# A change to a kernel

A Trainium2 kernel in raw Bass. Each change is traced through the code before it is run; then its result is given, and at the end why.

## The inputs

From the reference program:

~~~python
D_MODEL = 2048
BATCH = 1
SEQ = 256
DEPTH = 2
GRID_W = 64
HEAD_DIM = 128
A_HEADS = 8
A_KV_HEADS = 2
B_HEADS = 4
B_Q_LORA = 512
B_KV_LORA = 256
B_NOPE = 128
B_ROPE = 64
B_V = 128
C_HEADS = 4
WIN_ROWS = 8
WIN_COLS = 16
D_MIX = A_HEADS * HEAD_DIM + B_HEADS * B_V + C_HEADS * HEAD_DIM
Q_BLOCK = 128
ROPE_THETA = 10000.0
NORM_EPS = 1e-6
IN_SPLITS = (
    A_HEADS * HEAD_DIM,
    A_KV_HEADS * HEAD_DIM,
    A_KV_HEADS * HEAD_DIM,
    A_HEADS * HEAD_DIM,
    B_Q_LORA,
    B_KV_LORA,
    B_ROPE,
    B_HEADS * B_V,
    C_HEADS * HEAD_DIM,
    C_HEADS * HEAD_DIM,
    C_HEADS * HEAD_DIM,
    C_HEADS * HEAD_DIM,
)
D_IN = sum(IN_SPLITS)
DEPTH_2 = 1
MIX_WIDTH = D_MODEL
NSA_HEAD_DIM = 64
NSA_HEADS = (MIX_WIDTH // 2) // NSA_HEAD_DIM
NSA_KV_HEADS = max(1, NSA_HEADS // 4)
NSA_GROUP = NSA_HEADS // NSA_KV_HEADS
NSA_WIDTH = NSA_HEADS * NSA_HEAD_DIM
NSA_KV_WIDTH = NSA_KV_HEADS * NSA_HEAD_DIM
CMP_LEN = 32
CMP_STRIDE = 16
CMP_HIDDEN = 128
EPS = 1e-6
def setup_inputs(seed=0):
    out = dict(first_inputs(seed))
    for name, value in second_inputs(seed + 1).items():
        if name != "x":
            out[name + "_2"] = value
    return out
def setup_inputs(seed=0):
    import zlib
    import numpy as np
    out = dict(_drawn_inputs(seed))
    spreads = {}
    factors = {'b_q_norm': 2.673,
     'b_ada_2': 7.85,
     'g_norm_mix_2': 8.0,
     'g_norm_ffn_2': 26.553,
     'g_norm_final_2': 8.058,
     'cmp_pe_k_2': 8.0,
     'cmp_pe_v_2': 43.693,
     'cmp_k_w1_2': 3.299,
     'cmp_k_w2_2': 3.147,
     'g_nsa_out_2': 64.0,
     'g_ret_out_2': 8.0,
     'peer_u_2': 2.669}
    for name, (base, spread) in spreads.items():
        noise = np.random.default_rng([zlib.crc32(name.encode()), seed]).standard_normal(out[name].shape)
        drawn = base * np.exp(spread * noise) if base else spread * noise
        out[name] = __import__('jax').numpy.asarray(drawn.astype(out[name].dtype))
    for name, factor in factors.items():
        out[name] = (out[name] * factor).astype(out[name].dtype)
    return out
~~~

## The kernel

This version passes the check below. Parts that the changes do not touch are left out, as marked.

~~~python
from contextlib import ExitStack
import numpy as np
import concourse.bass as bass
from concourse import mybir
P = 128
F32 = mybir.dt.float32
F32R = mybir.dt.float32r
F16 = mybir.dt.float16
U32 = mybir.dt.uint32
ALU = mybir.AluOpType
ACT = mybir.ActivationFunctionType
AX = mybir.AxisListType.X
SEQ, DM = 256, 2048
T = SEQ // P
KD = DM // P
LAYERS = 2
HD = 128
# ... lines 18 to 20 left out
NSA_HEADS, NSA_D = 16, 64
CMP_LEN, CMP_STRIDE = 32, 16
NCMP = (SEQ - CMP_LEN) // CMP_STRIDE + 1
RET_HEADS = 8
PEER_HEADS, KEYS, TOPK = 8, 128, 16
PAIRS = PEER_HEADS * TOPK
MODS = 6
R = 4
UNIT = 2048
TM_G, FM_G, LAT_G, WO_G = 6, 6, 1, 4
LAYER_G = TM_G + FM_G + LAT_G + WO_G
# ... lines 32 to 39 left out
PART = KEYS // PARTS
PART_G = PART // R
EXPERT_ORDER = ("U0", "U1", "V0", "U2", "V1", "U3", "V2", "V3")
G_OF = {name: G_EXP + i * PART_G for i, name in enumerate(EXPERT_ORDER)}
# ... lines 44 to 47 left out
BATCH = 8
# ... lines 49 to 62 left out
A_Q, A_K, A_V, B_CQ, C_V, B_CKV, B_KR, TM_W = 0, 1024, 1280, 1536, 2048, 2560, 2816, 3072
# ... lines 64 to 66 left out
T_BANKS = (4, 5, 6, 7, 2, 3, 4, 5)
TM2_BANKS = (4, 5, 6, 2, 4, 5, 6, 2)
WQ_BANKS = (4, 5, 6, 7, 0, 1, 2, 3)
EARLY = (8, 13)
TM_END = B_KR + 64 - (TM_G - 1) * 512
GATE_CHUNKS = 16
C_Q, C_K, FM_C = 16, 20, 24
# ... lines 74 to 119 left out
        self.eng, self.sem, self.base, self.n = eng, sem, 0, 0
# ... lines 121 to 130 left out
ACTS = WL + 2 * UNIT
# ... lines 132 to 134 left out
def block(nc, stream, ada, cond, small, const1, const2, decays, keys, nbr_bias, g_post, g_final, x, out):
    ctx = ExitStack()
    def sb(name, shape, dt=F32):
        return ctx.enter_context(nc.sbuf_tensor(name, shape, dt))
    def sem(name):
        return ctx.enter_context(nc.semaphore(name))
    with ctx:
        X = sb("X", [P, T, DM])
# ... lines 143 to 147 left out
        gsc = sb("gsc", [P, 2, KD])
# ... lines 149 to 169 left out
        ps = ctx.enter_context(nc.psum_tensor("ps", [P, 8, 512], F32))
        def area(at, *dims, buf=BIG):
            n = int(np.prod(dims))
            v = buf[:, at:at + n]
            if len(dims) == 1:
                return v
            names = "abcd"[:len(dims)]
            spec = "p (" + " ".join(names) + ") -> p " + " ".join(names)
            return v.rearrange(spec, **dict(zip(names, dims)))
# ... lines 179 to 181 left out
        ident, one, power = small_of("ident"), small_of("one"), small_of("pow")
        g_pre = small_of("g_pre", 4, KD)
        g_cq, g_ckv = small_of("b_qn", 2, 4), small_of("b_kvn", 2, 2)
        Xn = area(ACTS, T, DM)
# ... lines 186 to 188 left out
        PT = area(ACTS, T, TM_W)
        PF = area(ACTS + 6144, FM_C, SEQ)
        OT = PF[:, 0:KD, :]
        ROT, C1 = ACTS + 12288, ACTS + 14848
# ... lines 193 to 198 stand in the diff
        qn_heads, qp_heads = [q.rearrange("p t (h q) -> p t h q", h=2) for q in (qnT, qpT)]
        knT, kpT = area(WL + 2048, 4, SEQ), area(WL + 3072, SEQ)
        prob = [area(HH + 1024 * i, 2, T, SEQ) for i in range(2)]
# ... lines 202 to 259 left out
        ss2, rstd2 = stat[:, 0:2], stat[:, 2:4]
# ... lines 261 to 278 left out
        unit_done = sem("unit_done")
# ... lines 280 to 282 left out
        x_load = [sem(f"x_load{j}") for j in range(3)]
# ... lines 284 to 286 left out
        x_done, xb_done, xg_done, grow_done = sem("x_done"), sem("xb_done"), sem("xg_done"), sem("grow_done")
        gg_done, xg_sum = sem("gg_done"), sem("xg_sum")
        ysq_done, ylast_sq, yg_done = sem("ysq_done"), sem("ylast_sq"), sem("yg_done")
        tm_free, fm_free = sem("tm_free"), sem("fm_free")
        half_done, shaped, act_passed = sem("half_done"), sem("shaped"), sem("act_passed")
        sq_done, prs_done, xn_done = sem("sq_done"), sem("prs_done"), sem("xn_done")
        ht_full, ht_act, ht_dve = sem("ht_full"), sem("ht_act"), sem("ht_dve")
        mod_sum, mod_done = sem("mod_sum"), sem("mod_done")
        dve_step, pool_step = sem("dve_step"), sem("pool_step")
# ... lines 296 to 298 left out
        qpt_full, qpt_done = sem("qpt_full"), sem("qpt_done")
        s_full, nb_done, exp_done, p_ready = sem("s_full"), sem("nb_done"), sem("exp_done"), sem("p_ready")
# ... lines 301 to 306 stand in the diff
        gsc_done, kz_done, cin_done = sem("gsc_done"), sem("kz_done"), sem("cin_done")
        hid_done, kc_full, kc_done = sem("hid_done"), sem("kc_full"), sem("kc_done")
# ... lines 309 to 334 left out
        TM_N = TM_G + WO_G
# ... lines 336 to 339 left out
        N_U = N_WQ + WQ_G * R
# ... lines 341 to 343 left out
        def _(sp):
            sp.dma_start(ring[:, 0, :], stream[0]).then_inc(w_ready[0], 16)
            sp.dma_start(SM[:, :], small).then_inc(small_ready, 16)
            sp.dma_start(X[:, 0, :], x[0, 0:P, :]).then_inc(x_load[0], 16)
            for half in range(2):
                cols = slice(half * (DM // 2), (half + 1) * (DM // 2))
                sp.dma_start(X[:, 1, cols], x[0, P:2 * P, cols]).then_inc(x_load[1 + half], 16)
# ... lines 351 to 359 left out
            for g in (G_CMP + 1, G_CMP + 2):
                for s in range(R):
                    if s < 2:
                        sp.wait_ge(lo_done, g * R + (s + 1 - R))
                    else:
                        sp.wait_ge(unit_done, g * R + (s + 1 - R))
# ... lines 366 to 376 left out
            sp.wait_ge(unit_done, G_OF["V3"] * R)
            sp.dma_start(gfin, g_final).then_inc(gfin_ready, 16)
            for j in range(4):
# ... lines 380 to 382 left out
                sp.dma_start(out[0, t * P:(t + 1) * P, cols], X[:, t, cols]).then_inc(out_done, 16)
            sp.wait_ge(out_done, 16 * 4)
        @blk.tensor
        def _(pe):
            mm = pe.matmul
            def unit(g, s):
                pe.wait_ge(w_ready[s], 16 * (g + 1))
            def settle():
                pe.sem_inc(pe_passed, 1)
            def keep_awake(n, bank):
                for _ in range(n):
                    mm(ps[:, bank, 0:P], ident, ident, start=True, stop=True)
# ... lines 395 to 410 left out
            def rows_group(g, n, pair, cols=512, use=None, layer=None, after_first=None, place=(0, 1, 2, 3), begun=0, rest=(), between=None):
                if not begun:
                    pe.wait_ge(tm_free, n + 1)
                for s in range(R):
                    if s == 1:
                        for norm, part in rest:
                            transposed(norm, part)
                    if between is not None and s:
                        between(s)
                    if s or not begun:
                        if use is not None:
                            operand_part(use, s)
                        if layer is not None:
                            norm_part(layer, s)
                        split(g, s)
                    rows_slice(g, s, pair, cols, place, 0 if s else begun, 24).then_inc(unit_done, 1)
                    if after_first is not None and s == 0:
                        after_first()
            def up(g, c, n, use=None, halves=None, free=1):
                pe.wait_ge(fm_free, n + free)
# ... lines 431 to 445 left out
                for k in range(KD):
                    if halves is not None and k == KD // 2:
                        split(g, c)
                        settle()
                    last = mm(ps[:, 4 + c, 0:SEQ], wl[:, c % 2, k * P:(k + 1) * P], hh[:, k, :], start=False,
                              stop=(k == KD - 1), skip_group_check=True)
                last.then_inc(unit_done, 1)
            def prenorm(i, banks):
                for b in range(8):
                    if b % 2 == 0:
                        pe.wait_ge(xn_done, i * 8 + (b + 2))
                    for kk in range(2):
                        k = 2 * b + kk
                        for t in range(T):
                            last = pe.transpose(ps[:, banks[b], kk * SEQ + t * P:kk * SEQ + (t + 1) * P],
                                                Xn[:, t, k * P:(k + 1) * P], ident)
                    last.then_inc(ht_full, 1)
            def transposed(i, part, banks=T_BANKS):
                pe.wait_ge(xn_done, i * 8 + 2 * (part + 1))
                for b in (2 * part, 2 * part + 1):
                    for kk in range(2):
# ... lines 467 to 482 stand in the diff
                pe.wait_ge(qk_ready, 2 * (l + 1))
                for b in range(5):
                    if b == 4:
                        pe.wait_ge(fm_free, (l + 1) * FM_C + R)
                    for half in range(2):
                        for t in range(T):
                            at = (2 * b + half) * HD
                            last = pe.transpose(ps[:, b, half * SEQ + t * P:half * SEQ + (t + 1) * P],
                                                PT[:, t, at:at + HD], ident)
# ... lines 492 to 500 left out
                def scores(j):
                    i, pair = j // 2, 2 * (j % 2)
# ... lines 503 to 527 left out
                last.then_inc(unit_done, 1)
# ... lines 529 to 533 left out
                last.then_inc(unit_done, 1)
# ... lines 535 to 545 left out
                last.then_inc(unit_done, 1)
# ... lines 547 to 554 left out
                last.then_inc(unit_done, 1)
# ... lines 556 to 565 left out
                for j in range(ROUNDS):
                    i, pair, buf = j // 2, 2 * (j % 2), j % 2
# ... lines 568 to 574 left out
                    if j == ROUNDS - 2:
                        pe.wait_ge(tm_free, l * TM_N + (TM_G + 1))
# ... lines 577 to 584 left out
                            pe.wait_ge(qpt_done, l + 1)
                            settle()
                        scores(j + 2)
# ... lines 588 to 593 stand in the diff
                    for hh2 in range(2):
                        h = pair + hh2
                        for kt in range(T):
                            v = (PT[:, kt, A_V + i * HD:A_V + (i + 1) * HD] if i < 2 else
                                 vB[:, kt, h * HD:(h + 1) * HD] if i == 2 else
                                 PT[:, kt, C_V + h * HD:C_V + (h + 1) * HD])
                            last = mm(ps[:, 6 + buf, hh2 * SEQ:(hh2 + 1) * SEQ], v, probT[buf][:, hh2, kt, :],
                                      start=(kt == 0), stop=(kt == 1))
# ... lines 602 to 608 stand in the diff
                for k in range(4 * part, 4 * part + 4):
                    for t in range(T):
                        last = mm(ps[:, 3 + 4 * t, 0:NGATE], hT[:, k, t * P:(t + 1) * P],
                                  c2("w_gate", KD, NGATE)[:, k, :], start=(k == 0), stop=(k == KD - 1))
                if part == 3:
                    last.then_inc(gates_full, 1)
            def between_first(s):
                if s < 3:
                    transposed(LAYERS, s + 1, TM2_BANKS)
                gates(s)
            transposed(LAYERS, 0, TM2_BANKS)
            transposed(LAYERS, 1, TM2_BANKS)
            pe.wait_ge(c2_ready, 16)
            gates(0)
            for i in range(TM2_G):
                if i == 1:
                    pe.wait_ge(gw_done, 1)
                rows_group(G_TM2 + i, N_TM2 + i, i % 2, use=None if i else LAYERS, between=None if i else between_first)
            def compress(w):
                pe.wait_ge(cin_done, w + 1)
                for u in range(2):
                    unit(G_CMP + w, 2 + u)
                    for j in range(16):
                        last = mm(ps[:, w, 0:4 * NCMP], ring[:, 2 + u, j * P:(j + 1) * P],
                                  cmp_in[w][:, :, 16 * u + j, :], start=(u == 0 and j == 0), stop=(u == 1 and j == 15))
                    last.then_inc(unit_done, 1)
            def compressed_keys():
                pe.wait_ge(hid_done, 1)
                mm(ps[:, 2, 0:4 * NCMP], c2("w2k"), hid[:, 0:4 * NCMP], start=True, stop=True).then_inc(kc_full, 1)
# ... lines 638 to 711 left out
            pe.wait_ge(fm_free, N_WQ + R - 1)
            for i in range(8):
# ... lines 714 to 734 left out
                else:
                    pe.wait_ge(fm_free, N_WQ + R)
# ... lines 737 to 752 left out
            def nsa_rows(c):
                for t in range(T):
                    src = onsa[:, t * NSA_HEADS + 2 * c:t * NSA_HEADS + 2 * c + 2, :].rearrange("p a b -> p (a b)")
# ... lines 756 to 881 left out
            def down_half_last(g, c, p):
                split(g, c)
                for t in range(T):
# ... lines 885 to 891 left out
                    last.then_inc(unit_done if t else half_ready, 1)
            def down_half_unit(g, c, p, first, free=None):
                split(g, c)
                for i2 in range(2):
                    for t in range(T):
                        if t and not i2 and free is not None:
                            pe.wait_ge(fm_free, free)
# ... lines 899 to 904 left out
                last.then_inc(unit_done, 1)
            def down_halves(q):
                pe.wait_ge(g_used, (q + 1) * PART)
                for p in range(2):
# ... lines 909 to 911 left out
                    def slots(i, first=False, end=False):
                        for c in range(R):
# ... lines 914 to 917 left out
                            if begins and c == 1:
                                pe.wait_ge(fm_free, N_U + PARTS * PART + R)
# ... lines 920 to 936 left out
            pe.wait_ge(fm_free, N_WQ + WQ_G * R - 1 + R)
            pe.wait_ge(keys_ready, 16)
            key_scores(0, 0, 12)
            pe.wait_ge(fm_free, N_U + R)
# ... lines 941 to 962 left out
        def _(act):
            def f(o, i, func, **kw):
                return nc.scalar.activation(o, i, func, **kw)
            def square_sums():
                act.wait_ge(x_load[0], 16)
                f(Xn[:, 0, :], X[:, 0, :], ACT.Square, accum_out=ss2[:, 0:1]).then_inc(sq_done, 1)
                for half in range(2):
                    act.wait_ge(x_load[1 + half], 16)
                    cols = slice(half * (DM // 2), (half + 1) * (DM // 2))
                    f(Xn[:, 1, cols], X[:, 1, cols], ACT.Square, accum_out=xs[:, half:half + 1]).then_inc(sq_done, 1)
            def prenorm(i, use, scale, shift, banks, weights=None):
                for part in range(4):
# ... lines 975 to 985 left out
                    f(hh[:, 4 * part:4 * part + 4, :], hT[:, 4 * part:4 * part + 4, :], ACT.Copy).then_inc(hh_done, 1)
            def quarters(src):
                return [src[:, 4 * part:4 * part + 4, :] for part in range(4)]
            def high_operand(parts):
                for part in range(4):
                    f(hh[:, 4 * part:4 * part + 4, :], parts[part], ACT.Copy).then_inc(hh_done, 1)
            def high(g, c, free=False, cols=512, after=None):
                act.wait_ge(w_ready[c], 16 * (g + 1))
                if not free:
                    act.wait_ge(unit_done, g * R + (c - 1) if after is None else after)
                return f(blocks(wh[:, c % 2, :], cols), blocks(ring[:, c, :], cols), ACT.Copy)
            def next_high_halves(g, c):
                g, c = g + (c + 1) // R, (c + 1) % R
                act.wait_ge(unit_done, g * R + (c - 1))
                for half, signal in ((0, hi_half), (1, hi_done)):
                    cols = slice(half * (UNIT // 2), (half + 1) * (UNIT // 2))
                    if half == 0:
                        act.wait_ge(w_ready[c], 16 * (g + 1))
# ... lines 1004 to 1009 stand in the diff
                rows_out(dst, g, col, pair, cols)
            def rows_out(dst, g, col, pair, cols=512):
                act.wait_ge(unit_done, g * R + R)
                f(dst[:, :, bass.ds(col, cols)], ps[:, 2 * pair:2 * pair + 2, 0:cols], ACT.Copy).then_inc(tm_free, 1)
# ... lines 1014 to 1021 stand in the diff
            square_sums()
            for l in range(LAYERS):
                if l:
                    next_high(l * LAYER_G, 0, True)
                for b in range(8):
                    if b == 2 and l == 0:
                        next_high(l * LAYER_G, 0, True)
                    if b == 6:
                        next_high(l * LAYER_G, 1)
                    act.wait_ge(ht_full, l * 8 + (b + 1))
                    for k in (2 * b, 2 * b + 1):
                        ins = f(hh[:, k, :], ps[:, T_BANKS[b], (k % 2) * SEQ:(k % 2 + 1) * SEQ], ACT.Copy, scale=gcol[:, k:k + 1])
                    ins.then_inc(nh_done, 1)
                if l == 0:
                    act.wait_ge(cond_ready, 16)
# ... lines 1037 to 1054 stand in the diff
                    act.wait_ge(tr_full, 8 * l + (b + 1))
                    f(qkT[:, 2 * b:2 * b + 2, :], ps[:, b, :], ACT.Copy).then_inc(tr_done, 1)
                def exps(j):
                    i, buf = j // 2, j % 2
                    act.wait_ge(nb_done, ROUNDS * l + (j + 1))
                    scale = {0: HD ** -0.5, 1: HD ** -0.5, 2: (HD + 64) ** -0.5, 3: 1.0}[i]
                    for h in range(2):
                        for t in range(T):
                            o = prob[buf][:, h, t, :]
                            src = o if i == 3 else ps[:, 2 * buf + h, t * SEQ:(t + 1) * SEQ]
                            last = f(o, src, ACT.Exp, scale=scale, bias=nb[:, buf, 2 * h + t:2 * h + t + 1],
                                     accum_out=rs[:, buf, 2 * h + t:2 * h + t + 1])
                    last.then_inc(exp_done, 1)
                def transposed_out(j):
                    act.wait_ge(t_full, ROUNDS * l + (j + 1))
                    f(probT[j % 2], ps[:, 4:6, :], ACT.Copy).then_inc(pt_done, 1)
# ... lines 1071 to 1073 left out
                act.wait_ge(unit_done, gl * R + 1)
                f(qnT, ps[:, 4:6, :], ACT.Copy).then_inc(lat_done, 1)
                act.wait_ge(unit_done, gl * R + 3)
                f(knT, ps[:, 4:6, :], ACT.Copy).then_inc(lat_done, 1)
                act.wait_ge(unit_done, gl * R + 4)
                f(vB, ps[:, 6:8, :], ACT.Copy).then_inc(lat_done, 1)
                act.sem_inc(hi_done, R)
                gw0 = l * LAYER_G + (TM_G + FM_G + LAT_G)
                def high_heads(part):
                    at = 4 * PLACE[part]
                    f(hh[:, at:at + 4, :], OT[:, 4 * part:4 * part + 4, :], ACT.Copy).then_inc(hh_done, 1)
                for j in range(ROUNDS):
                    if j == 2:
                        high(gw0, 0).then_inc(hi_done, 1)
                    if j < ROUNDS - 2:
# ... lines 1089 to 1092 left out
                        if j == 2:
                            act.wait_ge(o_done, ROUNDS * l + 2)
                            act.sem_inc(act_passed, 1)
# ... lines 1096 to 1100 left out
                act.sem_inc(act_passed, 1)
                high_heads(1)
                act.wait_ge(t_full, ROUNDS * (l + 1))
                f(probT[1], ps[:, 4:6, :], ACT.Copy).then_inc(pt_done, 1)
# ... lines 1105 to 1108 left out
                for i in range(WO_G):
                    g = l * LAYER_G + (TM_G + FM_G + LAT_G + i)
                    for c in range(R):
                        if i or c:
                            next_high(g, c)
                        if i and c == 0:
                            act.wait_ge(tm_free, l * TM_N + (TM_G + i + 2))
# ... lines 1116 to 1128 left out
                act.wait_ge(unit_done, g * R + R)
                for t in range(T):
                    if t:
                        act.wait_ge(yg_done, 5 * l + 4)
                    f(lsquares[:, t, 0:512], ps[:, 2 + t, :], ACT.Square,
                      accum_out=ypart[:, t, WO_G - 1:WO_G]).then_inc(tm_free if t else ylast_sq, 1)
# ... lines 1135 to 1156 left out
            def chunk_high(chunk):
                g, c = fm2_unit(chunk)
                late = chunk - CMP_CHUNK
                high(g, c, after=(g - 1) * R + (c + 1) if 2 <= late < 6 else None).then_inc(hi_done, 3 if late in (1, 3) else 1)
            for j in range(FM2_C):
# ... lines 1162 to 1165 left out
                if j == CMP_CHUNK + 2:
                    act.wait_ge(unit_done, G_CMP * R + R)
                    f(hid[:, 0:4 * NCMP], ps[:, 0, 0:4 * NCMP], ACT.Gelu_apprx_tanh).then_inc(hid_done, 1)
                elif j == CMP_CHUNK + 4:
                    act.wait_ge(unit_done, (G_CMP + 1) * R + R)
# ... lines 1171 to 1212 left out
            def nsa_chunks(first):
                for c in range(first, first + 4):
                    act.wait_ge(ot_full, c // 2 + 1)
                    f(OT2[0][:, c, :], ps[:, 2 + (c // 2) % 2, (c % 2) * SEQ:(c % 2 + 1) * SEQ], ACT.Copy,
                      scale=c2("g_nsa")[:, c:c + 1]).then_inc(ot_done, 1)
# ... lines 1218 to 1263 left out
            def high_v(g, c, q):
                high(g, c)
                chunk = (g - G_OF[f"V{q}"]) * R + c
# ... lines 1267 to 1289 left out
            def up_quarter(q):
                g0, dst = G_OF[f"U{q}"], act_e[q % 2]
# ... lines 1292 to 1296 left out
                g, chunk, n0 = g0 + PART_G - 1, PART - R, N_U + q * PART
# ... lines 1298 to 1395 left out
        def _(pool):
# ... lines 1397 to 1423 left out
            for j in range(3):
                pool.wait_ge(x_load[j], 16)
# ... lines 1426 to 1438 left out
            for l in range(LAYERS):
# ... lines 1440 to 1446 left out
                pool.wait_ge(unit_done, l * (LAYER_G * R) + (TM_G + FM_G) * R)
                pool.sem_inc(pool_passed, 1)
# ... lines 1449 to 1452 left out
                pl.tensor_tensor(nb8, nb8, c1("nbr")[:, None, :].to_broadcast([P, 8, SEQ]), ALU.add).then_inc(bias_masked, 1)
                modulation(l_att + ADA_ATT // 2, 2)
                pool.wait_ge(o_done, ROUNDS * (l + 1))
                pool.sem_inc(pool_passed, 1)
# ... lines 1457 to 1467 left out
                pool.wait_ge(tm_free, l * TM_N + (TM_N + 2))
                pool.sem_inc(pool_passed, 1)
# ... lines 1470 to 1473 left out
                pool.sem_inc(pool_passed, 1)
                steps(pl.tensor_scalar(xsum3, xgpart[:, :, 3], 2.0 / DM, 0.0, ALU.mult, ALU.add))
                pool.wait_ge(gg_done, 8 * l + 8)
                pool.sem_inc(pool_passed, 1)
# ... lines 1478 to 1491 left out
                pl.tensor_tensor(rstd2, ms2, power[:, 0:T], ALU.pow).then_inc(prs_done, 1)
            pool.wait_ge(x_done, T * (LAYERS + 1))
# ... lines 1494 to 1497 left out
            pool.wait_ge(unit_done, G_FM2 * R + 1)
# ... lines 1499 to 1504 left out
            pool.wait_ge(unit_done, G_WO2 * R)
# ... lines 1506 to 1518 left out
            pool.sem_inc(pool_passed, 1)
# ... lines 1520 to 1533 left out
            for p in range(4):
                cols = slice(p * 512, (p + 1) * 512)
                pool.wait_ge(y_weighted, p + 1)
                pl.tensor_tensor(X[:, 0, cols], X[:, 0, cols], ysum[1][:, 0, cols], ALU.add).then_inc(x_first, 1)
            for t in range(T):
                col = slice(t, t + 1)
# ... lines 1540 to 1547 left out
                pool.sem_inc(pool_passed, 1)
                steps(pl.tensor_scalar(ms2[:, col], ypart[:, t, 3:4], 1.0 / DM, ss2[:, col], ALU.mult, ALU.add))
                steps.done()
                pl.tensor_tensor(rstd2[:, col], ms2[:, col], power[:, 0:1], ALU.pow).then_inc(frs_done, 1)
        @blk.vector
        def _(dve):
# ... lines 1554 to 1556 left out
            def normed(block):
                cols = slice(block * 512, (block + 1) * 512)
                for t in range(T):
                    ts(Xn[:, t, cols], X[:, t, cols], rstd2[:, t:t + 1], None, ALU.mult).then_inc(xn_done, 1)
            def x_block(l, block):
# ... lines 1562 to 1573 stand in the diff
                if weights is None:
                    for block in range(4):
                        normed(block)
                else:
                    for block in range(2):
                        next_block(LAYERS - 1, block)
                def shifted(part):
                    b = 2 * part
                    dve.wait_ge(ht_full, 8 * i + (b + 1))
                    for kk in range(2):
                        k = 2 * b + kk
                        o, src = hT[:, k, :], ps[:, banks[b], kk * SEQ:(kk + 1) * SEQ]
                        ts(o, src, scale(k), shift(k), ALU.mult, ALU.add).then_inc(ht_dve, 1)
# ... lines 1587 to 1600 left out
                dve.sem_inc(dve_passed, 1)
            def quarters(src):
                return [src[:, 4 * part:4 * part + 4, :] for part in range(4)]
            def low_part(src, use, part, at=None):
# ... lines 1605 to 1607 left out
                tt(hl[:, k, :], src, hh[:, k, :].bitcast(F32), ALU.subtract).then_inc(hl_done, 1)
            def low_operand(parts, use):
# ... lines 1610 to 1612 left out
                dve.sem_inc(dve_passed, 1)
# ... lines 1614 to 1616 left out
                          ALU.subtract)
            def next_low(g, c, cols=512):
                low(g + (c + 1) // R, (c + 1) % R, cols).then_inc(lo_done, 1)
# ... lines 1620 to 1625 stand in the diff
                w = aring[:, h, :]
                stt(w, w, 1.0, crow[:, h, :], ALU.mult, ALU.mult,
                    accum_out=mod_parts[:, bass.ds(first * 2 + j, 1)]).then_inc(a_used, 1)
            def take_modulation(part):
                first, end = MOD_CUTS[part], MOD_CUTS[part + 1]
                cols = slice(first, end)
                pair = mod_parts[:, 2 * first:2 * end].rearrange("p (a b) -> p a b", b=2)
                dve.wait_ge(a_used, 2 * end + 2)
                tt(mod[:, cols], pair[:, :, 0], pair[:, :, 1], ALU.add).then_inc(mod_sum, 1)
                dve.wait_ge(mod_sum, part + 1)
                tt(mod[:, cols], mod[:, cols], small_of("b_ada")[:, cols], ALU.add).then_inc(mod_done, 1)
            def swapped(src, tmp, sin, heads, half):
# ... lines 1638 to 1640 left out
                for s in range(2):
                    st(tt(split(tmp)[:, :, :, s, :], split(src)[:, :, :, 1 - s, :],
                          s5[:, None, :, s, :].to_broadcast([P, heads, 2, half]), ALU.mult))
                st.done()
            def rotate(dst, src, tmp, cos, sin, heads, half):
                swapped(src, tmp, sin, heads, half)
                st(tt(dst, src, cos[:, None, :].to_broadcast([P, heads, cos.shape[-1]]), ALU.mult))
                st.done()
                return tt(dst, dst, tmp, ALU.add)
            low(0, 0).then_inc(lo_done, 1)
            dve.wait_ge(small_ready, 16)
            for j in range(3):
                dve.wait_ge(x_load[j], 16)
# ... lines 1654 to 1660 stand in the diff
                st(v.tensor_copy(glat[:, 4:6], g_ckv[:, l, :]))
                st.done()
            def scales(a, j):
                stt(gsc[:, a, :], mod[:, j * KD:(j + 1) * KD], 1.0, g_pre[:, LAYERS + a, :], ALU.add, ALU.mult).then_inc(gsc_done, 1)
# ... lines 1665 to 1691 stand in the diff
                dve.sem_inc(dve_passed, 1)
                dve.wait_ge(c_ready, 1)
                dve.wait_ge(c1_ready, 16)
                l_ada = l * (ADA_LAYER // 2)
                for j in range((TM_G - 2) * R):
                    if j > 1:
# ... lines 1698 to 1703 stand in the diff
                def head_squares(t):
                    sq = (rot1, rot2)[t]
                    qk = PT[:, t, 0:QK_HEADS * HD].rearrange("p (h d) -> p h d", d=HD)
                    st(tt(sq, qk, qk, ALU.mult))
                    cq = PT[:, t, B_CQ:B_CQ + 512]
                    st(stt(junk[t], cq, 1.0, cq, ALU.mult, ALU.mult, accum_out=ssq[:, 20 + t:21 + t]))
                    st.done()
                def sums_of(t):
                    sq = (rot1, rot2)[t]
                    ckv = PT[:, t, B_CKV:B_CKV + 256]
# ... lines 1714 to 1730 left out
                def gains():
                    st(tt(rot1[:, 0:8], rot1[:, 0:8], g_qk[:, l, 0, :].unsqueeze(1).to_broadcast([P, 8, HD]), ALU.mult))
                    st(tt(rot1[:, 8:10], rot1[:, 8:10], g_qk[:, l, 1, :].unsqueeze(1).to_broadcast([P, 2, HD]), ALU.mult))
# ... lines 1734 to 1736 left out
                def turn(t):
                    st(tt(heads_of(t), rot1, c1("cos", T, HD)[:, t, None, :].to_broadcast([P, QK_HEADS, HD]), ALU.mult))
                    st.done()
                    tt(heads_of(t), heads_of(t), rot2, ALU.add).then_inc(qk_ready, 1)
                    dve.wait_ge(qk_ready, l * 2 + (t + 1))
                for j in range(FM_G * R):
# ... lines 1743 to 1749 stand in the diff
                    elif j == 2:
                        sums_of(0)
                    elif j == 3:
                        head_squares(1)
                    elif j == 4:
                        sums_of(1)
                        dve.sem_inc(qss_done, 1)
# ... lines 1757 to 1770 left out
                        latents()
                    elif j == 10:
# ... lines 1773 to 1779 stand in the diff
                for k in range(6):
                    dve.wait_ge(tr_full, 8 * l + (6 + k // 2))
# ... lines 1782 to 1784 left out
                def maxima(j):
                    i, buf = j // 2, j % 2
                    dve.wait_ge(s_full, ROUNDS * l + (j + 1))
                    pair = ps[:, 2 * buf:2 * buf + 2, :]
                    src = pair.rearrange("p h (t k) -> p (h t) k", t=T)
                    scale = {0: HD ** -0.5, 1: HD ** -0.5, 2: (HD + 64) ** -0.5, 3: 1.0}[i]
                    if i == 3:
# ... lines 1792 to 1796 left out
                        src = prob[buf].rearrange("p h t k -> p (h t) k")
                    st(v.tensor_reduce(mx[:, buf, 0:4], src, AX, ALU.max))
                    st.done()
                    ts(nb[:, buf, 0:4], mx[:, buf, 0:4], -scale, None, ALU.mult).then_inc(nb_done, 1)
                def low_heads(part):
                    low_part(OT[:, 4 * part:4 * part + 4, :], l, part, PLACE[part])
                def normalise(j):
# ... lines 1804 to 1808 left out
                    tt(p4, p4, rinv[:, buf, 0:4].unsqueeze(2).to_broadcast([P, 4, SEQ]), ALU.mult).then_inc(p_ready, 1)
# ... lines 1810 to 1815 left out
                dve.wait_ge(unit_done, gl * R + 2)
# ... lines 1817 to 1829 left out
                dve.wait_ge(unit_done, gl * R + R)
                dve.sem_inc(lo_done, R)
                dve.wait_ge(shaped, (l + 1) * GATE_CHUNKS)
                g0 = l * LAYER_G + (TM_G + FM_G + LAT_G)
                for j in range(ROUNDS):
# ... lines 1835 to 1850 left out
                    tt(OT[:, heads, :].rearrange("p h k -> p (h k)"), ps[:, 6 + j % 2, :],
                       PF[:, heads, :].rearrange("p h k -> p (h k)"), ALU.mult).then_inc(o_done, 1)
# ... lines 1853 to 1857 left out
                dve.sem_inc(dve_passed, 1)
# ... lines 1859 to 1864 left out
                for j in range(WO_G * R):
# ... lines 1866 to 1876 left out
                    if i and c == 1:
# ... lines 1878 to 1881 left out
                        tt(Y[:, :, w], Y[:, :, w], gpost[:, w].unsqueeze(1).to_broadcast([P, T, 512]), ALU.mult).then_inc(yg_done, 1)
# ... lines 1883 to 1887 left out
                dve.wait_ge(unit_done, (g0 + WO_G) * R)
# ... lines 1889 to 1895 left out
                dve.sem_inc(dve_passed, 1)
# ... lines 1897 to 1919 left out
            def blocks_of(w, half, gp):
                chunk, rows = (KC, VC)[w], slice(half * 64, half * 64 + 64)
                for a in range(2):
                    src = PF2[rows, chunk + gp, :].rearrange("p (n b) -> p b n", b=16)[:, :, a:a + NCMP]
# ... lines 1924 to 1990 left out
            def padded_keys(br):
                if br == 0:
                    dve.wait_ge(zeroed, 4)
                chunk = (KS, KW)[br]
# ... lines 1995 to 2058 left out
            def normed_retention(i):
                dve.wait_ge(rrs_done, i + 1)
                for t in range(T):
                    src = ps[:, 4 + 2 * i:6 + 2 * i, :].rearrange("p b (r t e) -> p t b r e", r=2, t=T)[:, t]
# ... lines 2063 to 2137 left out
            def low_v(g, c, q):
                low(g, c)
                chunk = (g - G_OF[f"V{q}"]) * R + c
# ... lines 2141 to 2150 left out
            summed = [0]
# ... lines 2152 to 2180 left out
            for t in range(T):
# ... lines 2182 to 2201 left out
                for s in range(2):
                    for part in range(2):
                        picks, heads = slice(part * PAIRS // 2, (part + 1) * PAIRS // 2), slice(part * 4, part * 4 + 4)
                        shape = [P, PAIRS // 2, TOPK]
# ... lines 2206 to 2263 left out
            def gate_sum(n, bank, b):
                dve.wait_ge(g_full, n + 1)
                src = ps[:, bank:bank + 2, :].rearrange("p k c -> p (k c)").rearrange("p (t s i) -> p i t s", t=BATCH, s=4)
# ... lines 2267 to 2280 left out
            def gate_slots(q, g, i, begins=False, pieces=None):
                dst = act_e[(q + 1) % 2]
# ... lines 2283 to 2360 left out
            def up_quarter(q):
# ... lines 2362 to 2377 left out
                dst, chunk = act_e[q % 2], PART - R
# ... lines 2379 to 2466 left out
def col(vec):
# ... lines 2468 to 2598 left out
~~~

## The check

Each version is built for the chip and then run in the instruction-level simulator with its race detector on. The run must end, and the outputs must be finite and agree with the reference within bounds. A version can fail by a data race, a semaphore race, a deadlock, NaN or inf, wrong values, a read of memory that it has not written, or a refusal by the build. The simulator fills memory that was never written with NaN and refuses most reads of bytes that still belong to an earlier tile.

## Change 1, to the kernel above

~~~diff
--- before.py
+++ after.py
@@ -193,6 +193,7 @@
         rot1, rot2 = area(ROT, QK_HEADS, HD), area(ROT + 1280, QK_HEADS, HD)
         junk = [area(ROT + 1280, 512), area(ROT, 512)]
         krot = area(0, 2, T, 64)
+        rrow = area(256 + DM, SEQ)
         qkT = area(WH, QK_HEADS, SEQ)
         cqT, ckvT = area(WH + 2560, 4, SEQ), area(WH + 3584, 2, SEQ)
         qnT, qpT, vB = PT[:, :, 512:1024], PT[:, :, B_CQ:B_CQ + 512], PT[:, :, 0:512]
@@ -301,6 +302,7 @@
         t_full, pt_done, pv_full, o_done = sem("t_full"), sem("pt_done"), sem("pv_full"), sem("o_done")
         s_masked = sem("s_masked")
         yrs_done = sem("yrs_done")
+        rrow_full, rrow_done, fm_scaled = sem("rrow_full"), sem("rrow_done"), sem("fm_scaled")
         pe_passed, pool_passed, dve_passed = sem("pe_passed"), sem("pool_passed"), sem("dve_passed")
         decay_ready = [sem("decay_ready0"), sem("decay_ready1")]
         c2_ready, zeroed, gates_full, gw_done = sem("c2_ready"), sem("zeroed"), sem("gates_full"), sem("gw_done")
@@ -467,16 +469,25 @@
                         k = 2 * b + kk
                         for t in range(T):
                             last = pe.transpose(ps[:, banks[b], kk * SEQ + t * P:kk * SEQ + (t + 1) * P],
-                                                Xn[:, t, k * P:(k + 1) * P], ident)
+                                                X[:, t, k * P:(k + 1) * P], ident)
                     last.then_inc(ht_full, 1)
+            def root_row(l):
+                pe.wait_ge(prs_done, l + 1)
+                for t in range(T):
+                    last = mm(ps[:, 7, t * P:(t + 1) * P], rstd2[:, t:t + 1].to_broadcast([P, P]), ident, start=True, stop=True)
+                last.then_inc(rrow_full, 1)
             pe.wait_ge(small_ready, 16)
+            for j in range(3):
+                pe.wait_ge(x_load[j], 16)
             with pe.Fori(0, LAYERS) as l:
-                for part in range(3):
+                for part in range(2):
                     transposed(l, part)
                 for i in range(TM_G - 2):
-                    rows_group(l * LAYER_G + i, l * TM_N + i, i % 2, layer=None if i else l, rest=() if i else ((l, 3),))
+                    rows_group(l * LAYER_G + i, l * TM_N + i, i % 2, layer=None if i else l, rest=() if i else ((l, 2), (l, 3)))
+                root_row(l)
                 for p, cols in ((0, 512), (1, TM_END)):
                     rows_group(l * LAYER_G + (TM_G - 2 + p), l * TM_N + (TM_G - 2 + p), p, cols)
+                pe.wait_ge(rrow_done, l + 1)
                 with pe.Fori(0, FM_G) as i:
                     for c in range(R):
                         up(l * LAYER_G + i + TM_G, c, l * FM_C + i * R + c)
@@ -588,6 +599,7 @@
                     pe.wait_ge(pt_done, ROUNDS * l + (j + 1))
                     if j == 0:
                         pe.wait_ge(lat_done, 3 * l + 3)
+                        pe.wait_ge(fm_scaled, (l + 1) * FM_C)
                         settle()
                     if j >= 2:
                         pe.wait_ge(o_done, ROUNDS * l + (j - 1))
@@ -602,7 +614,8 @@
                     last.then_inc(pv_full, 1)
                 for i in range(WO_G):
                     rows_group(gw + i, l * TM_N + (TM_G + i), i % 2, use=None if i else l, place=PLACE, begun=0 if i else EARLY[1])
-                keep_awake(40, 7)
+                keep_awake(20, 7)
+            keep_awake(20, 7)
             def gates(part):
                 pe.wait_ge(hh_done, LAYERS * 4 + (part + 1))
                 settle()
@@ -1004,6 +1017,15 @@
                     f(wh[:, c % 2, cols], ring[:, c, cols], ACT.Copy).then_inc(signal, 1)
             def next_high(g, c, free=False, cols=512):
                 high(g + (c + 1) // R, (c + 1) % R, free, cols).then_inc(hi_done, 1)
+            def rooted_slots(g, col, pair, cols=512, after=512):
+                for c in range(R):
+                    next_high(g, c, False, cols if c < R - 1 else after)
+                rooted_out(g, col, pair, cols)
+            def rooted_out(g, col, pair, cols=512):
+                act.wait_ge(unit_done, g * R + R)
+                for t in range(T):
+                    last = f(PT[:, t, col:col + cols], ps[:, 2 * pair + t, 0:cols], ACT.Copy, scale=rstd2[:, t:t + 1])
+                last.then_inc(tm_free, 1)
             def rows_slots(dst, g, col, pair, free=False, cols=512, after=512):
                 for c in range(R):
                     next_high(g, c, free and c == 0, cols if c < R - 1 else after)
@@ -1014,8 +1036,11 @@
             def half_out(dst, g, c, chunk):
                 act.wait_ge(unit_done, g * R + (c + 1))
                 f(dst[:, chunk, :], ps[:, 4 + c, SEQ:2 * SEQ], ACT.Copy).then_inc(half_done, 1)
-            def shape(dst, n, chunk, func):
-                act.wait_ge(fm_free, n + (R + 1))
+            def shape(dst, n, chunk, func, summed=None):
+                if summed is None:
+                    act.wait_ge(fm_free, n + (R + 1))
+                else:
+                    act.wait_ge(summed, n + 1)
                 act.sem_inc(act_passed, 1)
                 f(dst[:, chunk, :], dst[:, chunk, :], func).then_inc(shaped, 1)
             high(0, 0, True).then_inc(hi_done, 1)
@@ -1037,18 +1062,19 @@
                     f(crow, crow, ACT.Silu).then_inc(c_ready, 1)
                 for c in range(2, R):
                     next_high(l * LAYER_G, c)
-                rows_out(PT, l * LAYER_G, 0, 0)
+                act.wait_ge(prs_done, l + 1)
+                rooted_out(l * LAYER_G, 0, 0)
                 for i in range(1, TM_G - 2):
-                    rows_slots(PT, l * LAYER_G + i, i * 512, i % 2)
+                    rooted_slots(l * LAYER_G + i, i * 512, i % 2)
                 g = l * LAYER_G + (TM_G - 2)
-                rows_slots(PT, g, (TM_G - 2) * 512, 0, after=TM_END)
-                rows_slots(PT, g + 1, (TM_G - 1) * 512, 1, cols=TM_END)
+                rooted_slots(g, (TM_G - 2) * 512, 0, after=TM_END)
+                rooted_slots(g + 1, (TM_G - 1) * 512, 1, cols=TM_END)
                 for j in range(FM_C - 1):
                     next_high(l * LAYER_G + (TM_G + j // R), j % R)
                     if j:
                         half_out(PF, l * LAYER_G + (TM_G + (j - 1) // R), (j - 1) % R, j - 1)
                     if 2 <= j < GATE_CHUNKS + 2:
-                        shape(PF, l * FM_C + (j - 2), j - 2, ACT.Silu)
+                        shape(PF, l * FM_C + (j - 2), j - 2, ACT.Silu, fm_scaled)
                 for j in (FM_C - 2, FM_C - 1):
                     half_out(PF, l * LAYER_G + (TM_G + j // R), j % R, j)
                 for b in range(0, 5, 2):
@@ -1562,12 +1588,12 @@
                 w = slice(block * 512, (block + 1) * 512)
                 for t in range(T):
                     stt(X[:, t, w], Y[:, t, w], yr[:, t:t + 1], X[:, t, w], ALU.mult, ALU.add).then_inc(
-                        x_done if block == 3 else xb_done, 1)
+                        xn_done if l + 1 < LAYERS else x_done if block == 3 else xb_done, 1)
             def next_block(l, block):
                 if block == 3:
                     dve.wait_ge(x_done, T * (l + 2))
                 else:
-                    dve.wait_ge(xb_done, 6 * l + 2 * (block + 1))
+                    dve.wait_ge(xb_done, 2 * (block + 1))
                 normed(block)
             def prenorm(i, use, scale, shift, banks, weights=None):
                 dve.wait_ge(prs_done, i + 1)
@@ -1620,6 +1646,10 @@
             def column_sum(dst, n, c, chunk):
                 dve.wait_ge(half_done, n + 1)
                 tt(dst[:, chunk, :], dst[:, chunk, :], ps[:, 4 + c, 0:SEQ], ALU.add).then_inc(fm_free, 1)
+            def rooted_sum(n, c, chunk):
+                column_sum(PF, n, c, chunk)
+                dve.wait_ge(fm_free, R + n + 1)
+                tt(PF[:, chunk, :], PF[:, chunk, :], rrow, ALU.mult).then_inc(fm_scaled, 1)
             def modulation(first, j):
                 h = j % 2
                 dve.wait_ge(a_ready[h], first * 16 + 16 * (j // 2 + 1))
@@ -1654,7 +1684,8 @@
             dve.sem_inc(tm_free, 2)
             dve.sem_inc(fm_free, 4)
             dve.sem_inc(a_used, 2)
-            dve.sem_inc(x_done, 2)
+            dve.sem_inc(x_done, 2 * LAYERS)
+            dve.sem_inc(xn_done, 8)
             def take_gains(l):
                 st(v.tensor_copy(gcol, g_pre[:, l, :]))
                 st(v.tensor_copy(glat[:, 0:4], g_cq[:, l, :]))
@@ -1665,27 +1696,16 @@
                 dve.wait_ge(gsc_done, a + 1)
             take_gains(0)
             for l in range(LAYERS):
-                dve.wait_ge(prs_done, l + 1)
-                for block in range(3):
-                    if l:
-                        if block == 2:
-                            x_block(l - 1, block)
-                        next_block(l - 1, block)
-                    else:
-                        normed(block)
                 for b in range(8):
                     dve.wait_ge(nh_done, l * 8 + (b + 1))
                     for k in (2 * b, 2 * b + 1):
                         ins = stt(hl[:, k, :], ps[:, T_BANKS[b], (k % 2) * SEQ:(k % 2 + 1) * SEQ], gcol[:, k:k + 1],
                                   hh[:, k, :].bitcast(F32), ALU.mult, ALU.subtract)
                     ins.then_inc(nl_done, 1)
+                    if l and b in (1, 3):
+                        x_block(l - 1, 2 + b // 2)
                     if b == 3:
                         next_low(l * LAYER_G, 0)
-                        if l:
-                            x_block(l - 1, 3)
-                            next_block(l - 1, 3)
-                        else:
-                            normed(3)
                     elif b == 5:
                         next_low(l * LAYER_G, 1)
                 dve.wait_ge(nl_done, l * 8 + 8)
@@ -1698,6 +1718,9 @@
                         next_low(l * LAYER_G + j // R, j % R)
                     modulation(l_ada, j)
                 for j in range(2 * R):
+                    if j == 1:
+                        dve.wait_ge(rrow_full, l + 1)
+                        v.tensor_copy(rrow, ps[:, 7, 0:SEQ]).then_inc(rrow_done, 1)
                     next_low(l * LAYER_G + (TM_G - 2 + j // R), j % R, TM_END if R - 1 <= j < 2 * R - 1 else 512)
                     if j < R + 2:
                         modulation(l_ada + (TM_G // 2 - 1) * R, j)
@@ -1743,7 +1766,9 @@
                     if j < FM_G * R - 1:
                         next_low(l * LAYER_G + (TM_G + j // R), j % R)
                     if j:
-                        column_sum(PF, l * FM_C + (j - 1), (j - 1) % R, j - 1)
+                        if j == 1:
+                            dve.wait_ge(rrow_done, l + 1)
+                        rooted_sum(l * FM_C + (j - 1), (j - 1) % R, j - 1)
                     if j == 1:
                         dve.wait_ge(tm_free, l * TM_N + (TM_G + 2))
                         head_squares(0)
@@ -1773,7 +1798,7 @@
                         turn(1)
                     for a in FM_MODS[j]:
                         modulation(l_ada + ADA_TM // 2, a)
-                column_sum(PF, l * FM_C + (FM_C - 1), R - 1, FM_C - 1)
+                rooted_sum(l * FM_C + (FM_C - 1), R - 1, FM_C - 1)
                 for b in (1, 3):
                     dve.wait_ge(tr_full, 8 * l + (b + 1))
                     v.tensor_copy(qkT[:, 2 * b:2 * b + 2, :], ps[:, b, :].rearrange("p (a b) -> p a b", a=2)).then_inc(tr_done, 1)
~~~

### Trace

1. Hunks in order.
- `rrow = area(256 + DM, SEQ)`: a new 256-column view of BIG at 2304.
- New semaphores: `rrow_full`, `rrow_done`, `fm_scaled`.
- PE: the transposes read `X` instead of `Xn`. `root_row` writes bank 7. `x_load` waits are added. Parts 2 and 3 move inside the first row group. There is a `rrow_done` wait before the up units.
- PE attention: a wait on `fm_scaled >= (l+1)*FM_C`.
- PE: `keep_awake` is split 20 and 20.
- ACT: `rooted_slots` and `rooted_out` scale by `rstd2`. `shape` may wait on `fm_scaled`.
- ACT main loop: `prs_done` wait, and rooted forms for the six TM groups.
- DVE: `x_block` increments `xn_done` for layer 0. `next_block` counts `xb_done` without `6*l`.
- DVE: `rooted_sum`. The initial values become `x_done` 4 and `xn_done` 8.
- DVE: the `prs_done` wait and the `normed` calls leave the layer loop. `x_block(l-1, 2)` and `x_block(l-1, 3)` follow b=1 and b=3.
- DVE: `rrow` is copied from bank 7 at j=1, and `column_sum` becomes `rooted_sum`.

2. `xn_done` counts. `transposed(l, part)` waits for `l*8 + 2*(part+1)`. At l=0 the thresholds are 2, 4, 6, 8, all met by `dve.sem_inc(xn_done, 8)`. At l=1 they are 10, 12, 14, 16. `x_block(0, block)` adds 2 per block, reaching 16 after block 3. Where blocks 0 and 1 are called is left out; the old loop called `x_block` only for 2 and 3, so they run elsewhere. The prenorm after the layers starts from 16, and its first threshold is 18. The values agree.

3. `x_done` and `xb_done`. `x_done` was 2+2+2=6; now it is 4, plus 2 from layer 1, again 6, which matches `pool.wait_ge(x_done, T * (LAYERS + 1))` and `next_block(1, 3)`. `xb_done` gets 2, 4, 6 in layer 1 only, and the waits are `2*(block+1)`. Both agree.

4. Can layer 1 deadlock? PE does parts 0 and 1, giving `ht_full` 9 to 12. ACT gives `nh_done` 9 to 12, and DVE finishes b=1, runs `x_block(0,2)` (`xn_done` 14), finishes b=3, and runs `x_block(0,3)` (16). PE row group 0 runs s=0, then at s=1 waits for 14 and 16. Neither DVE step needs part 2 or 3. Slot 0's split signals come from left-out lines. No cycle is visible.

5. Bank reuse in the transposes. `T_BANKS` puts part 3 on banks 4 and 5, which held part 0. Part 3 is issued after `norm_part(l, 0)`, whose body is left out. Part 2 on banks 2 and 3 at l=1 follows `x_block(0,2)`, which needs `yr`. Pool waits for `tm_free` at `l*TM_N + (TM_N+2)` = 12, which includes ACT's last read of bank 3. Nothing printed breaks here.

6. `root_row`. `lhsT` is `rstd2[:, t]` broadcast to 128x128 and `rhs` is `ident`, so out[m, n] = rstd[n], which is the row wanted. Both matmuls use `start=True`; the second clears only bits, and the first one's data stays (the Trainium skill's PSUM page). Bank 7 held b=3, and the operand of four complete row groups needs it consumed. DVE copies after `rrow_full`, and PE waits for `rrow_done` before `up` writes bank `4 + c` = 7. Ordered.

7. `rooted_sum`. `fm_free` starts at 4 and is 4+n+1 after `column_sum`; the wait `R + n + 1` equals it. The in-place multiply then increments `fm_scaled` to n+1. `shape(..., n)` waits for n+1. Attention waits for 24 and then 48, and each layer gives 24. All match.

8. PT against Xn. Both start at ACTS. ACT's squares write `Xn`, and `rooted_out` writes PT after `prs_done >= 1`, which Pool raises after the square sums. `rstd2` is read by ACT under that same wait.

9. The removed xn chain also carried other orders. What else did the old `xn_done` order in layer 0? ACT's first loop reads `gcol`:
`act.wait_ge(ht_full, l * 8 + (b + 1))`, then `f(hh[:, k, :], ps[...], ACT.Copy, scale=gcol[:, k:k + 1])`.
The writer is DVE: `st(v.tensor_copy(gcol, g_pre[:, l, :]))` in `take_gains(0)`. Formerly DVE ran `take_gains(0)`, then `normed(0)` incremented `xn_done`, PE transposed and incremented `ht_full`, and ACT read. That chain put the gain copy first.

10. The new chain at l=0, b=0. ACT waits for `ht_full >= 1`. PE raises it after `small_ready`, three `x_load` waits and `xn_done >= 2`. The last is met by `dve.sem_inc(xn_done, 8)`, which stands before `take_gains` is even defined, so before `take_gains(0)` in DVE's stream. No later DVE event is in the path.

11. Is there another edge? ACT's stream before that read is `high(0, 0, True)` (with `free` true it waits only for `w_ready`), then `square_sums()` (`x_load` waits), then the loop at b=0, which has no extra wait. The line numbers show these places without a gap. PE's waits from its first `small_ready` to `transposed(0, 0)` are all printed. `st.done()` serves DVE's own step counter, and neither ACT nor PE's path waits for it. Nothing orders the `gcol` write before ACT's read. On the likely timing DVE copies 16 columns while ACT still squares 2048-wide rows, so values may be right, but the two accesses are unordered, and the architecture page of the Trainium skill calls the engines independent, synchronised only through semaphores.

12. Layer 1's `gcol`: the call for l=1 is in left-out lines; `x_block(0, 2)` no longer gates part 0, but blocks 0 and 1 do. No finding can be drawn.

13. `rrow` at BIG 2304 to 2560 lies after `krot` (0 to 256) by its offset; other tenants of that range are left out.

14. Weighing: counts, banks and arithmetic agree. The lost edge from `take_gains(0)` to ACT's `scale=gcol` read holds on every schedule and is met at the first activation of layer 0. A race detector that follows semaphores should report it before any output is compared. The forecast is a data race on `gcol`.

Verdict before the run: it fails with a data race (chance of passing: 8 in 100).

### Result

The version failed with a data race.

~~~text
RaceCondition: Single-core race (core 0)
READ(gsc) without proper synchronization with prior op WRITE(gsc) which is DVE instruction #2, but this READ is only synchronized with DVE instructions through #0.
Prior Instruction I-11652 : DVE TensorCopy out=[dt.float32@gsc_set:[[32, 128], [1, 16]]] in=[dt.float32@SM_set+161:[[461, 128], [1, 16]]]  update:S[dve_step]++1
Current Instruction I-8065 : ACT Activation wait:S[ht_full]>=1 out=[dt.float32r@hhl_set:[[8192, 128], [1, 256]]] in=[dt.float32@ps_set+2048:[[4096, 128], [1, 256]], 0, dt.float32@gsc_set:[[32, 128], [1, 1]], 0] func=ActivationFunctionType.Copy 
~~~

## Trying a fix

Steps 9 to 11 found it: the read is ACT's `scale=gcol` Copy at `ht_full` >= 1 (I-8065), the write DVE's 16-column TensorCopy from `take_gains(0)` (I-11652) in `gsc`. A count raised inside `take_gains` and awaited by ACT covers both layers, wherever the left-out call stands.

~~~diff
--- before.py
+++ after.py
@@ -304,4 +304,5 @@
         yrs_done = sem("yrs_done")
         rrow_full, rrow_done, fm_scaled = sem("rrow_full"), sem("rrow_done"), sem("fm_scaled")
+        gains_done = sem("gains_done")
         pe_passed, pool_passed, dve_passed = sem("pe_passed"), sem("pool_passed"), sem("dve_passed")
         decay_ready = [sem("decay_ready0"), sem("decay_ready1")]
@@ -1049,4 +1050,5 @@
                 if l:
                     next_high(l * LAYER_G, 0, True)
+                act.wait_ge(gains_done, l + 1)
                 for b in range(8):
                     if b == 2 and l == 0:
@@ -1692,4 +1694,5 @@
                 st(v.tensor_copy(glat[:, 4:6], g_ckv[:, l, :]))
                 st.done()
+                dve.sem_inc(gains_done, 1)
             def scales(a, j):
                 stt(gsc[:, a, :], mod[:, j * KD:(j + 1) * KD], 1.0, g_pre[:, LAYERS + a, :], ALU.add, ALU.mult).then_inc(gsc_done, 1)
~~~

DVE raises `gains_done` only after `st.done()`, and ACT waits for `l + 1` before its first `gcol` read, so the copy is ordered first in each layer. DVE needs `gcol` itself before its own layer loop, so the wait should not deadlock provided `take_gains` runs once per layer, which is likely. One more semaphore is used. The main risk is another order lost with the old `xn_done` chain, hidden until now in left-out lines. Chance of passing: 77 in 100.

The patched version gave wrong values.

~~~text
output 0 (1, 256, 2048): relative error 6.289e-01 (under 2e-2 is asked for); farthest at (0, 35, 445): -42.99555969238281 for 28.326759338378906
~~~

### A second try, on top of the first

The first fault is gone: the race on `gsc` is no longer reported, and a second fault that it hid now shows as wrong values, relative error 6.289e-01. Step 1 took the transposes as reading `X`, but `transposed` serves two phases. In the layer loop the root is applied later, by `rooted_out` and `rooted_sum`. The calls `transposed(LAYERS, part, TM2_BANKS)` feed the phase after the layers: there DVE still writes `X * rstd2` into `Xn` through `normed`, and `shifted` applies only `scale(k)` and `shift(k)` to the transposed banks. No root follows, so the change's `X[:, t, k * P:(k + 1) * P]` hands that phase an unnormalised operand. The repair has to give the layers `X` and the later calls `Xn`; a source argument does so without touching either sequence of counts.

~~~diff
--- before.py
+++ after.py
@@ -464,5 +464,5 @@
                                                 Xn[:, t, k * P:(k + 1) * P], ident)
                     last.then_inc(ht_full, 1)
-            def transposed(i, part, banks=T_BANKS):
+            def transposed(i, part, banks=T_BANKS, src=X):
                 pe.wait_ge(xn_done, i * 8 + 2 * (part + 1))
                 for b in (2 * part, 2 * part + 1):
@@ -471,5 +471,5 @@
                         for t in range(T):
                             last = pe.transpose(ps[:, banks[b], kk * SEQ + t * P:kk * SEQ + (t + 1) * P],
-                                                X[:, t, k * P:(k + 1) * P], ident)
+                                                src[:, t, k * P:(k + 1) * P], ident)
                     last.then_inc(ht_full, 1)
             def root_row(l):
@@ -629,8 +629,8 @@
             def between_first(s):
                 if s < 3:
-                    transposed(LAYERS, s + 1, TM2_BANKS)
+                    transposed(LAYERS, s + 1, TM2_BANKS, Xn)
                 gates(s)
-            transposed(LAYERS, 0, TM2_BANKS)
-            transposed(LAYERS, 1, TM2_BANKS)
+            transposed(LAYERS, 0, TM2_BANKS, Xn)
+            transposed(LAYERS, 1, TM2_BANKS, Xn)
             pe.wait_ge(c2_ready, 16)
             gates(0)
~~~

The later phase again transposes what `normed` wrote, and its `xn_done` thresholds 18 to 24 follow the 16 left by the layers, so PE reads `Xn` only after DVE's writes. The layer calls keep `X` with the root applied afterwards. No count or space changes. A skipped normalisation fits an error this large; what remains is an unseen tenant of `rrow`'s columns in the left-out lines, or a race that reading `X` had hidden. Chance of passing: 90 in 100.

The patched version passed the check.

The first run shows the `gsc` race gone; the second shows the wrong values gone once the calls after the layers read `Xn`. Together the patches cure both faults in the simulator, the patched version not having been run on a chip, and keep the rooted layers. ACT now waits on DVE's gains in each layer. Whether layer 1 needed that rests on left-out lines. The call of `take_gains` for layer 1 is left out too, but the passing run ended, so `gains_done` reached 2. The first forecast says that DVE needs `gcol` "before its own layer loop"; its reads are inside that loop, in `stt(hl[:, k, :], ...)`.

## Why change 1 failed

Two rules decide the case. A read on one engine needs a semaphore path from the finished write on another, as the architecture page of the Trainium skill has it. Formerly `xn_done` rose in `normed(0)`, after the gain copies, so the same read was ordered; a credit given ahead of the copies carries no such order.

The second rule comes from the code: a source may be exchanged only for callers whose later steps make up the difference. The layer loop's results get the root afterwards. The calls after the layers get none, and before the change `Xn` held the normalised values for both.

On a chip the edge is missing too, since engines synchronise only through semaphores. Whether stale gains would really be read depends on timing, not run.

The trace in hindsight. The forecast was right. Steps 9 to 11 decided it, and the message confirms them.

Step 14, "counts, banks and arithmetic agree", is false: `transposed(LAYERS, 0, TM2_BANKS)` also took the edited `X` source, though the prenorm after the layers still writes `Xn` through `normed`. The first try missed this second fault as well. Its run gave wrong values, and the patched version, which gives those calls `Xn`, passed.

Step 11, "ACT still squares 2048-wide rows", is unsupported: DVE copies after all three `x_load` waits, and ACT's last squares are `DM // 2` = 1024 wide. Its timing is a guess.

Step 1, "Parts 2 and 3 move inside the first row group", is false for part 3: the old call already had `rest=() if i else ((l, 3),)`, so only part 2 moves.

Step 12 says that `x_block(0, 2)` "no longer gates part 0", which is false: it never did. Part 0 of layer 1 waits for 10, and the old loop reached 10 in block 0, before `x_block(l - 1, block)` ran for block 2. That "blocks 0 and 1" gate part 0 now is false as well: the credit of 8 and one block's two increments make 10, and the second block is needed only for part 1.

Steps 2, 4, 5, 12 and 13 leaned on left-out lines. The passing run shows no fault there, but tests none of them alone; with the added wait in place it does not settle whether layer 1's `gcol` was ordered without it.

To carry over. When a change replaces real increments of a semaphore with an initial credit, list every write that stood before the old increments on that engine and check that each is complete before the credit, or that another semaphore path, such as `gains_done` here, orders it before the accesses that relied on the old increments. When a shared helper's source buffer is edited, check every caller.
